# A change to a kernel

A Trainium2 kernel in raw Bass. Each change is traced through the code before it is run; then its result is given, and at the end why.

## The inputs

From the reference program:

~~~python
D_MODEL = 1024
BATCH = 1
SEQ = 512
DEPTH = 1
GRID_W = 64
N_Q_HEADS = 16
N_KV_HEADS = 4
HEAD_DIM = 64
ROPE_THETA = 10000.0
Q_BLOCK = 128
SSD_EXPAND = 2
D_INNER = SSD_EXPAND * D_MODEL
SSD_HEAD_DIM = 64
N_SSD_HEADS = D_INNER // SSD_HEAD_DIM
N_SSD_GROUPS = 4
D_STATE = 128
D_CONV = 5
CHUNK = 128
D_FF = 4 * D_MODEL
EPS = 1e-6
ATTN_Q_DIM = N_Q_HEADS * HEAD_DIM
ATTN_KV_DIM = N_KV_HEADS * HEAD_DIM
CONV_DIM = D_INNER + 2 * N_SSD_GROUPS * D_STATE
D_IN_PROJ = ATTN_Q_DIM + 2 * ATTN_KV_DIM + CONV_DIM + D_INNER + 2 * N_SSD_HEADS + 2 * D_MODEL
DEPTH_2 = 2
N_A = max(1, DEPTH_2 // 2)
N_B = DEPTH_2 - N_A
D_RNN = 1280
RNN_BLOCKS = 10
RNN_BW = D_RNN // RNN_BLOCKS
CONV_WIDTH = 4
LRU_C = 8.0
N_HEADS = 8
QK_NOPE = 128
QK_ROPE = 64
V_DIM = 128
KV_RANK = 256
Q_RANK = 384
ATTN_SCALE = (QK_NOPE + QK_ROPE) ** -0.5
_drawn_inputs = setup_inputs
def setup_inputs(seed=0):
    out = dict(first_inputs(seed))
    for name, value in second_inputs(seed + 1).items():
        if name != "x":
            out[name + "_2"] = value
    return out
def setup_inputs(seed=0):
    import zlib
    import numpy as np
    out = dict(_drawn_inputs(seed))
    spreads = {}
    factors = {'norm1_w': 8.0,
     'norm2_w': 5.822,
     'q_norm_w': 8.0,
     'k_norm_w': 8.0,
     'conv_b': 8.0,
     'ssd_D': 8.0,
     'ssd_norm_w': 8.0,
     'norm_a_2': 4.027,
     'b_rg_2': 8.0,
     'b_ig_2': 8.0,
     'norm_kv_2': 8.0,
     'kv_norm_2': 8.0,
     'norm_b_2': 8.0,
     'q_norm_2': 8.0,
     'final_norm_2': 2.839}
    for name, (base, spread) in spreads.items():
        noise = np.random.default_rng([zlib.crc32(name.encode()), seed]).standard_normal(out[name].shape)
        drawn = base * np.exp(spread * noise) if base else spread * noise
        out[name] = __import__('jax').numpy.asarray(drawn.astype(out[name].dtype))
    for name, factor in factors.items():
        out[name] = (out[name] * factor).astype(out[name].dtype)
    return out
~~~

## The kernel

This version passes the check below. Parts that the changes do not touch are left out, as marked.

~~~python
from contextlib import ExitStack
import concourse.bass as bass
from concourse import mybir
F32 = mybir.dt.float32
F32R = mybir.dt.float32r
BF16 = mybir.dt.bfloat16
ALU = mybir.AluOpType
ACT = mybir.ActivationFunctionType
AX = mybir.AxisListType.X
P = 128
D_MODEL, SEQ = 1024, 512
N_Q, N_KV, HD = 16, 4, 64
# ... lines 13 to 19 left out
KT = D_MODEL // P
NCH = SEQ // P
PAIRS = D_INNER // P
PPG = PAIRS // N_GROUPS
# ... lines 24 to 27 left out
RT = D_RNN // P
# ... lines 29 to 35 left out
SLAB = BPS * P
RAW_RING, RING = 4, 7
# ... lines 38 to 80 left out
def plan():
# ... lines 82 to 132 left out
    for part in range(2):
        for m in range(KT):
            tile(("oa", part, m), RNN_HALF)
# ... lines 136 to 159 left out
TILES, ORDER, N_SLABS = plan()
# ... lines 161 to 175 left out
CONV_AT = {n: q for q, n in enumerate(CONV)}
NORMS = ([("n1", KT), ("ssd", PAIRS)] + [(name, 1) for name in QK] + [("n2", KT), ("na", KT), ("nkv", KT), ("ckv", CKT), ("cq", CQT), ("fin", KT)])
NORM_AT, STAT_AT, _n = {}, {}, 0
for _j, (_name, _w) in enumerate(NORMS):
    NORM_AT[_name], STAT_AT[_name] = _j, (_n, _w)
    _n += _w
TOKEN_NORMS = [name for name, _ in NORMS if name not in QK_AT]
ROOT_AT = {name: j for j, name in enumerate(TOKEN_NORMS)}
POOLED = {"ssd": PAIRS - 1, "n2": KT - 2, "na": KT - 1, "nkv": KT - 1, "fin": KT - 2}
POOL_AT, SUM_AT, SQ_USED, _p, _s = {}, {}, [], 0, 0
for _name, _w in NORMS:
    POOL_AT[_name] = _p
    for _k in range(_w):
        if _name == "n1":
# ... lines 190 to 192 left out
            _p += _k > 0
            SQ_USED.append(("pool", max(_p, POOL_AT[_name] + 1)))
        else:
            _s += 1
            SQ_USED.append(("pe", _s))
    SUM_AT[_name] = _s
ADA_W = 2 * D_MODEL
ADA_G = 3
# ... lines 201 to 206 stand in the diff
LAST_IN_BANK0 = [n for n in TILES if BANK_OF[n][0] == 0 and n in QK_AT or n == ("ga", N_EARLY - 2) and BANK_OF[n][0] == 0][-1]
LAST_TILE = {}
for _name in TILES:
    _, _at, _b = TILES[_name]
    for _s in range(_at // BPS, (_at + _b - 1) // BPS + 1):
        LAST_TILE[_s] = TILES[_name][0]
class Steps:
    def __init__(self, eng, sem):
# ... lines 215 to 218 left out
    def settle(self):
        self.eng.wait_ge(self.sem, self.n)
def build(nc, d):
    with ExitStack() as ctx:
        stack = [ctx]
        def sb(name, shape, dt=F32):
            return stack[-1].enter_context(nc.sbuf_tensor(name, shape, dt))
        def sem(name):
            return ctx.enter_context(nc.semaphore(name))
# ... lines 228 to 233 left out
        raw = [sb(f"w_raw{b}", [P, SLAB]) for b in range(RAW_RING)]
        whi = [sb(f"w_hi{b}", [P, SLAB], F32R) for b in range(RING)]
        wlo = [sb(f"w_lo{b}", [P, SLAB], F32R) for b in range(RING)]
        xF = sb("x_stream", [P, KT, SEQ])
        aH, aL = sb("a_hi", [P, KT, SEQ], F32R), sb("a_lo", [P, KT, SEQ], F32R)
# ... lines 239 to 247 left out
        std, rstd, rs_ssd = sb("std", [P, SEQ]), sb("rstd", [P, SEQ]), sb("rstd_ssd", [P, SEQ])
        roots = sb("roots_by_token", [P, NCH * len(TOKEN_NORMS)])
        ident, trif, trib, ones, blk64 = (cst[:, i * P:(i + 1) * P] for i in range(5))
        identb, mask_kq, mask_qk = (cstb[:, i * P:(i + 1) * P] for i in range(3))
        def col(name, i=0, n=1):
            a = PCOL[name][0] + i
            return prm[:, a:a + n]
        modc, gain1, gain2 = small[:, 0:48], small[:, 48:56], small[:, 56:64]
        csl, cth, eps = small[:, 64:72], small[:, 72:80], small[:, 80:81]
# ... lines 257 to 260 left out
        with Arena():
            ga_early = sb("gates_early", [P, N_EARLY, SEQ])
            with Arena():
                piece = [sb(f"ada_piece{b}", [P, 2, HALF_W]) for b in range(KT)]
# ... lines 265 to 293 left out
            with Arena():
                cH, cL = sb("c_hi", [P, KT, SEQ], F32R), sb("c_lo", [P, KT, SEQ], F32R)
                piece2 = [sb(f"ada2_piece{b}", [P, ADA_W]) for b in range(2)]
                acc2 = [sb(f"ada2_acc{b}", [P, ADA_W]) for b in range(2)]
# ... lines 298 to 308 left out
        with Arena():
            rope2 = (rs_ssd, rstd)
            turned_q = std
# ... lines 312 to 316 left out
            knH, knL, qnH, qnL = ([sb(f"{n}{b}", [P, SEQ], F32R) for b in range(2)]
                                  for n in ("knope_hi", "knope_lo", "qnope_hi", "qnope_lo"))
            vm = sb("v_tok", [P, NCH, VHEADS, V_DIM])
            rstd_kv, gate_x3, den_sum = (sb(n, [P, SEQ]) for n in ("rstd_kv", "gate_third", "prob_sum"))
            G = [t[4], t[5], gate_x3]
            PT2 = sb("probs2", [P, NCH, SEQ])
            ckf = PT2[:, 0:CQT, :]
        bank = [ctx.enter_context(nc.psum_tensor(f"bank{i}", [P, SEQ], F32)) for i in range(8)]
        PST = bank[2]
# ... lines 326 to 333 stand in the diff
        s_in, s_x, s_rope, s_x2, s_out = sem("inputs_in"), [sem(f"x_in{b}") for b in range(2)], sem("rope_in"), sem("x_again"), sem("out_done")
        w_in = [sem(f"slab_in{b}") for b in range(RAW_RING)]
        hi_done, lo_done = sem("slab_hi"), sem("slab_lo")
        gemm_done = sem("tile_done")
        evac = [sem(f"tile_evacuated{b}") for b in range(8)]
        v_step, a_step = sem("vector_step"), sem("scalar_step")
        vec_prep = sem("vector_prep")
        ada_in, ada2_in = ([sem(f"{n}{b}") for b in range(w)] for n, w in (("ada_in", KT), ("ada2_in", 2)))
        ada_acc, ada_red, mod_ready = sem("ada_added"), sem("ada_reduced"), sem("mod_ready")
        c_th, c_ready = sem("silu_c"), sem("silu_c_ready")
        mod_sum, mod_kept, mod_turned, mod1_ready = (sem(n) for n in ("mod1_rows", "mod1_rows_kept", "mod1_turned", "mod1_ready"))
        n1_added = sem("n1_squares_added")
        sq_ready, stat_mm, std_ready, rstd_ready = sem("square"), sem("square_summed"), sem("std"), sem("rstd")
        rows_ready, rows_kept, qk_std, qk_inv = sem("rstd_rows"), sem("rstd_rows_kept"), sem("qk_std"), sem("qk_rstd")
        sq_added = sem("squares_added")
        nfull = sem("normed")
        hiA, hiB, hiC, hiY, hiK, hiX = (sem(f"hi_{n}") for n in "ABCYKX")
        rdyA, rdyB, rdyC, rdyY, rdyK, rdyX = (sem(f"ready_{n}") for n in "ABCYKX")
# ... lines 352 to 385 left out
        def wait_tile(eng, name):
            eng.wait_ge(gemm_done, TILES[name][0] + 1)
# ... lines 388 to 390 left out
        def gb(name):
            return bank[BANK_OF[name][0]]
# ... lines 393 to 398 left out
        block = ctx.enter_context(nc.Block())
        @block.sync
        def _(sp):
            for n, dst in (("prm", prm), ("cst", cst), ("cstb", cstb), ("tb", tbc)):
                src = d[n].partition_broadcast(P) if n == "tb" else d[n]
                sp.dma_start(dst[:, :], src).then_inc(s_in, 16)
            for half in range(2):
                k = slice(half * KT // 2, (half + 1) * KT // 2)
# ... lines 407 to 413 stand in the diff
                for b in range(RAW_RING):
                    sp.wait_ge(lo_done, s0 + (b - RAW_RING + 1))
                    sp.dma_start(raw[b][:, :], d["ws"][bass.ds(s0 + b, 1)].rearrange("o p n -> (o p) n"))\
                        .then_inc(w_in[b], 16)
            for s in range(whole, N_SLABS):
                sp.wait_ge(lo_done, s - RAW_RING + 1)
                sp.dma_start(raw[s % RAW_RING][:, :], d["ws"][s]).then_inc(w_in[s % RAW_RING], 16)
            for m in range(KT):
                sp.wait_ge(fin_ready, m + 1)
                sp.dma_start(d["out"][m], xF[:, m, :]).then_inc(s_out, 16)
            sp.wait_ge(s_out, 16 * KT)
        @block.gpsimd
        def _(pool):
            def fill_attention():
                parts = [(vv[:, :, :, HD:HD + 1], 1.0)]
                parts += [(r32(kH[g][HD:HD + 1, :]), 1.0) for g in range(N_KV)]
                for n, (part, value) in enumerate(parts):
                    nc.gpsimd.memset(part, value).then_inc(fills, 1)
                    pool.wait_ge(fills, n + 1)
            def add_square(norm, k):
                n, step = STAT_AT[norm][0] + k, POOL_AT[norm] + k - 1
                pool.wait_ge(sq_ready, n + 1)
                if k == 1:
                    at = list(POOLED).index(norm)
                    pool.wait_ge(stat_mm, SUM_AT[list(POOLED)[at - 1] if at else "n1"])
# ... lines 439 to 461 left out
            for h in range(N_HEADS):
                last = ("gh", h + 2) if h + 2 < N_HEADS else ("qn", min(h + 1, N_HEADS - 1))
                at = (TILES[last][1] + TILES[last][2] - 1) // BPS + (1 if h + 2 < N_HEADS else RAW_RING)
# ... lines 465 to 473 left out
            def mask_exponents(i):
                for dd in range(2):
                    half, sign = Dm[:, 2 * dd:2 * dd + 2, :].rearrange("p r (c l) -> p (r c) l", c=NCH), 1 - 2 * dd
                    pool.wait_ge(raw_exp, 2 * i + dd + 1)
                    nc.gpsimd.affine_select(half, half, pattern=[[0, 2 * NCH], [sign, P]], compare_op=ALU.is_ge, fill=-1e30,
# ... lines 479 to 485 left out
            def low(n, done):
                b = n % RING
                pool.wait_ge(hi_done, done)
                nc.gpsimd.tensor_tensor(wlo[b][:, :], raw[n % RAW_RING][:, :], r32(whi[b][:, :]), ALU.subtract)\
# ... lines 490 to 516 left out
        def _(act):
# ... lines 518 to 520 left out
            def hi_upto(s):
                while state["hi"] <= min(s, N_SLABS - 1):
                    n = state["hi"]
                    act.wait_ge(w_in[n % RAW_RING], 16 * (n // RAW_RING + 1))
                    if n >= RING:
                        act.wait_ge(gemm_done, LAST_TILE.get(n - RING, 0) + 1)
                    A(whi[n % RING][:, :], raw[n % RAW_RING][:, :], ACT.Copy).then_inc(hi_done, 1)
                    state["hi"] += 1
            def tile_in(name):
                hi_upto(slab_of(name) + AHEAD)
# ... lines 531 to 537 left out
            def root(norm, scale):
                act.wait_ge(stat_mm, SUM_AT[norm])
                A(by_token(norm), PST[:, 0:NCH], ACT.Sqrt, bias=eps, scale=scale).then_inc(std_ready, 1)
            def keep_rows(norm, out):
                act.wait_ge(rows_ready, ROOT_AT[norm] + 1)
                A(out[:, :], PST[:, :], ACT.Copy).then_inc(rows_kept, 1)
            act.wait_ge(s_in, 64)
            act.wait_ge(vec_prep, 1)
            A(cth, col("c", 0, KT), ACT.Tanh, scale=0.5).then_inc(c_th, 1)
            for k in range(KT):
                if k % (KT // 2) == 0:
# ... lines 549 to 565 stand in the diff
                tile_in(name)
                wait_evac(act, name)
                if q >= 2:
                    act.wait_ge(conv_done, q - 1)
                A(t[2 + q % 2][:, :], t[q % 2][:, :], ACT.Tanh).then_inc(conv_th, 1)
            def gate_early(name):
                tile_in(name)
                inc_evac(A(ga_early[:, name[1], :], gb(name)[:, :], ACT.Tanh, scale=0.5), name)
            def z_act(i):
# ... lines 575 to 579 left out
            inc_evac(A(dtF, gb(("dt",))[0:R2, :], ACT.Copy), ("dt",))
# ... lines 581 to 586 left out
            hi_upto(slab_of(("C", 0)) + AHEAD)
# ... lines 588 to 590 left out
            A(csF, YP[0:R2, :], ACT.Copy).then_inc(cs_sb, 1)
# ... lines 592 to 605 left out
            def gated_high(i):
                act.wait_ge(yz_ready, i + 1)
                A(bH[:, i % KT, :], t_yz[i % 2], ACT.Copy, scale=w05[:, i:i + 1]).then_inc(hiB, 1)
                square("ssd", i, t_yz[i % 2], 0.5)
            for i in range(PAIRS):
                g = i // PPG
                if i % PPG == 0:
                    act.wait_ge(bt_done, g + 1)
                    A(BT[:, :, :], STB[:, :], ACT.Copy).then_inc(bt_ev, 1)
# ... lines 615 to 618 left out
                if between(i):
                    hi_upto(slab_of(between(i)[0]) + AHEAD)
                if i == 0:
                    act.wait_ge(lncs_ready, 1)
                for r in range(4):
                    h = (r // 2) * N_SSD + 2 * i + r % 2
                    for c in range(NCH):
                        w = slice(c * P, (c + 1) * P)
                        ins = A(Dm[:, r, w], csB[:, r, w], ACT.Identity, bias=lnCs[:, c, h:h + 1])
# ... lines 628 to 630 left out
                A(XS[2][:, :, :], XT[:, :], ACT.Copy).then_inc(x_kept, 1)
# ... lines 632 to 640 left out
                for name in between(i):
# ... lines 642 to 645 left out
                    elif name[0] == "so":
                        hi_upto(slab_of(name) + AHEAD)
# ... lines 648 to 651 left out
            hi_upto(slab_of(("so", N_GROUPS - 1, KT - 1)) + AHEAD)
# ... lines 653 to 656 left out
            def qk_copy(name):
# ... lines 658 to 662 left out
                inc_evac(A(t[j % 2][:, :], gb(name)[:, :], ACT.Copy, scale=col(name[0] + "n")), name)
            def qk_root(name):
# ... lines 665 to 671 left out
                A(out[:, :], PST[:, :], ACT.Sqrt, bias=eps).then_inc(qk_std, 1)
            def max_row(h):
                act.wait_ge(rows_done, h + 1)
                A(qL[h % Q_RING][HD:HD + 1, :], ROW[0:1, :], ACT.Copy, scale=-1.0).then_inc(row_ready, 1)
# ... lines 676 to 695 left out
            def round_pair(u):
                act.wait_ge(turned, u + 1)
                A(bH[:, u, :], OT[:, :], ACT.Copy).then_inc(hiB, 1)
# ... lines 699 to 714 left out
            def ada2_load(p):
                if p >= KT + 2:
                    act.wait_ge(ada_acc, p - KT - 1)
                act.dma_start(piece2[p % 2][:, :], d["ada"][p]).then_inc(ada2_in[p % 2], 16)
# ... lines 719 to 722 left out
            for m in range(KT):
# ... lines 724 to 732 left out
                A(cH[:, m, :], t[4 + m % 2][:, :], ACT.Copy, scale=0.5).then_inc(hiC, 1)
# ... lines 734 to 737 left out
            act.dma_start(xF[:, :, :], d["x"]).then_inc(s_x2, 16)
# ... lines 739 to 743 left out
            for k in range(KT):
                act.wait_ge(nfull, KT + k + 1)
                A(aH[:, k, :], t[k % 2][:, :], ACT.Identity, bias=modc[:, 3 * KT + k:3 * KT + k + 1]).then_inc(hiA, 1)
            for f in range(FQ):
# ... lines 748 to 755 left out
                for m in range(KT):
                    hi_upto(slab_of(("m2", f, m)) + AHEAD)
                    if f == FQ - 1:
                        wait_evac(act, ("m2", f, m))
                        A(aH[:, m, :], xF[:, m, :], ACT.Copy, scale=col("na", m)).then_inc(hiA, 1)
# ... lines 761 to 764 left out
            def conv_first(n):
# ... lines 766 to 769 left out
                A(xacc[n % XB][:, :], gb(("xb", n))[:, :], ACT.Identity, scale=col("cw2", 3 * RT + n),
                  bias=col("cb2", n)).then_inc(c20, 1)
            def conv_hi(n):
# ... lines 773 to 775 left out
                A(xH[n % XB][:, :], xacc[n % XB][:, :], ACT.Copy).then_inc(hiX, 1)
            def gates(n):
# ... lines 778 to 786 left out
                inc_evac(A(t[4 + n % 2][:, :], gb(("ig", n))[:, :], ACT.Tanh, scale=0.5,
                           bias=hbr[:, RT + n:RT + n + 1]), ("ig", n))
                wait_evac(act, ("rg", n))
                A(t2[:, n, :], t[2][:, :], ACT.Tanh, scale=nsp[:, n:n + 1], bias=nsp[:, n:n + 1]).then_inc(t2_done, 1)
                if n:
                    act.wait_ge(am1_done, n)
                A(t[3][:, :], t[2][:, :], ACT.Exp, scale=nsp2[:, n:n + 1], bias=nsp2[:, n:n + 1]).then_inc(a_exp, 1)
            def roots(first, count):
# ... lines 795 to 803 left out
                for n in range(first, first + count):
                    A(t2[:, n, :], t2[:, n, :], ACT.Identity, bias=ones[:, 0:1]).then_inc(a_full, 1)
# ... lines 806 to 811 left out
            def gate_hi(n):
                act.wait_ge(y2_ready, n + 1)
                dst, ev = (bH[:, n, :], hiB) if n < KT else (yH[n - KT][:, :], hiY)
                A(dst, yF[:, :], ACT.Copy, scale=0.5).then_inc(ev, 1)
# ... lines 816 to 838 left out
            for m in range(KT):
                hi_upto(slab_of(("oa", 1, m)) + AHEAD)
                wait_evac(act, ("oa", 1, m))
                A(aH[:, m, :], xF[:, m, :], ACT.Copy, scale=col("nkv", m)).then_inc(hiA, 1)
# ... lines 843 to 845 left out
            for part in range(2):
                act.dma_start(rope2[part][:, :], d["rope2"][part]).then_inc(rope2_in, 16)
            hi_upto(slab_of(("ck", 0)) + AHEAD)
            for k in range(KT):
# ... lines 850 to 853 left out
                A(bH[:, k, :], xF[:, k, :], ACT.Copy, scale=col("nb", k)).then_inc(hiB, 1)
# ... lines 855 to 866 left out
            for i in range(CKT):
                act.wait_ge(ck_x, i + 1)
                A(ckH[:, i, :], t[i % 2][:, :], ACT.Copy).then_inc(hiK, 1)
# ... lines 870 to 883 left out
            def key_hi(h):
                tile_in(("kn", h))
                A(knH[h % 2][:, :], gb(("kn", h))[:, :], ACT.Copy).then_inc(kn_hi, 1)
            def query_hi(h):
                tile_in(("qn", h))
                A(qnH[h % 2][:, :], gb(("qn", h))[:, :], ACT.Copy).then_inc(qn_hi, 1)
            def max_row2(h):
                act.wait_ge(rows2, h + 1)
                A(qrL[h % 2][QK_ROPE:QK_ROPE + 1, :], M[0][0:1, :], ACT.Copy, scale=-1.0).then_inc(row2, 1)
            def round_head(h):
                act.wait_ge(yb, h + 1)
                A(aH[:, h, :], t[2][:, :], ACT.Copy, scale=0.5).then_inc(hiA, 1)
            for i in range(CQT):
                act.wait_ge(ck_x, CKT + i + 1)
                A(cqH[:, i, :], t[i % 2][:, :], ACT.Copy).then_inc(hiK, 1)
# ... lines 899 to 927 left out
            for m in range(KT):
                hi_upto(slab_of(("ob", m)) + AHEAD)
                wait_evac(act, ("ob", m))
                square("fin", m, xF[:, m, :])
            root("fin", 1.0 / D_MODEL)
        @block.tensor
        def _(pe):
            mm = nc.tensor.matmul
# ... lines 936 to 941 left out
            def weights(name):
                _, at, blocks = TILES[name]
                for n in range(at, at + blocks):
                    if n == at or n % BPS == 0:
                        pe.wait_ge(lo_done, n // BPS + 1)
                    yield n // BPS % RING, (n % BPS) * P
            def split_mm(out, lh, ll, rh, rl, first, last):
                mm(out, lh, rh, start=first, stop=False)
                mm(out, lh, rl, start=False, stop=False)
                return mm(out, ll, rh, start=False, stop=last)
            def feature_tile(name, hi, lo, ready=None, mid=None):
                start(name)
                blocks = TILES[name][2]
                for k, (b, o) in enumerate(weights(name)):
                    if ready:
                        pe.wait_ge(*(ready(k) if callable(ready) else (ready[0], ready[1] + k + 1)))
                    ins = split_mm(gb(name)[:, :], whi[b][:, o:o + P], wlo[b][:, o:o + P], hi(k), lo(k), k == 0,
                                   k == blocks - 1)
                    if mid and k == blocks // 2 - 1:
                        mid()
                ins.then_inc(gemm_done, 1)
            def tile_pair(names, hi, lo, ready):
# ... lines 964 to 966 left out
                for k, parts in enumerate(zip(*(weights(name) for name in names))):
                    pe.wait_ge(*ready(k))
                    for name, (b, o) in zip(names, parts):
                        ins = split_mm(gb(name)[:, :], whi[b][:, o:o + P], wlo[b][:, o:o + P], hi(k), lo(k), k == 0,
                                       k == blocks - 1)
                        if k == blocks - 1:
                            ins.then_inc(gemm_done, 1)
            def in_a(k):
                return aH[:, k, :]
            def in_a_lo(k):
                return aL[:, k, :]
# ... lines 978 to 981 left out
            def sum_squares(src, first, last):
                for c in range(NCH):
                    ins = mm(PST[:, c:c + 1], src[:, c * P:(c + 1) * P], ones[:, 0:1], start=(first and c == 0),
# ... lines 985 to 996 left out
            def qk_stat(name):
# ... lines 998 to 1003 left out
                mm(PST[:, :], blk64, sq[n % 2][:, :], start=True, stop=True).then_inc(stat_mm, 1)
            def rows(norm):
                pe.wait_ge(rstd_ready, ROOT_AT[norm] + 1)
                r = by_token(norm)
                for c in range(NCH):
                    ins = nc.tensor.transpose(PST[:, c * P:(c + 1) * P], r[:, c:c + 1].broadcast_to([P, P]), ident)
                ins.then_inc(rows_ready, 1)
            def ada_reduce(src, j):
                pe.wait_ge(ada_acc, KT * j)
                if j > 1:
                    pe.wait_ge(mod_ready, j - 1)
# ... lines 1015 to 1050 stand in the diff
            ins.then_inc(dt_turned, 1)
            feature_tile(("B", 0), in_a, in_a_lo)
            feature_tile(("C", 0), in_a, in_a_lo)
            pe.wait_ge(a_ready, 1)
            for c in range(NCH):
                for dd, tri in ((0, trif), (1, trib)):
                    r = slice(dd * N_SSD, (dd + 1) * N_SSD)
                    mm(STB[:, c * R2 + dd * N_SSD:c * R2 + (dd + 1) * N_SSD], tri, aT[:, c, r], start=True, stop=True)
                    mm(YP[r, c * P:(c + 1) * P], aT[:, c, r], tri, start=True, stop=True)
                ins = mm(STF[:, c * R2:(c + 1) * R2], ones, aT[:, c, :], start=True, stop=True)
            ins.then_inc(cs_done, 1)
            feature_tile(("xs", 0), in_a, in_a_lo)
            feature_tile(("z", 0), in_a, in_a_lo)
            pe.wait_ge(decb, 1)
            pe.wait_ge(tot_e, 1)
            def mixer_tile(name, mid=None):
                if name[0] != "so":
                    feature_tile(name, in_a, in_a_lo)
                    return
                half = name[1] % 2 * PPG
                feature_tile(name, lambda k: bH[:, half + k, :], lambda k: bL[:, half + k, :], (rdyB, PPG * name[1]), mid)
            for i in range(PAIRS):
# ... lines 1073 to 1077 left out
                for c in range(NCH):
                    ins = nc.tensor.transpose(XT[:, c * P:(c + 1) * P], xsF[i % 2][:, c * P:(c + 1) * P], ident)
                ins.then_inc(xt_done, 1)
                if pg == 0:
# ... lines 1082 to 1085 left out
                    for c in range(NCH):
                        ins = nc.tensor.transpose(STB[:, c * P:(c + 1) * P], BF[g % 2][:, c * P:(c + 1) * P], ident)
                    ins.then_inc(bt_done, 1)
                    for c in range(NCH):
                        w = slice(c * P, (c + 1) * P)
                        ins = mm(STF[:, w], BF[g % 2][:, w], CF[g % 2][:, w], start=True, stop=True)
# ... lines 1092 to 1101 left out
                for c in range(NCH - 1):
                    mm(STF[:, c * P:(c + 1) * P], BT[:, c, :], XS[0][:, c, :], start=True, stop=True)
                    ins = mm(STB[:, c * P:(c + 1) * P], BT[:, c + 1, :], XS[1][:, c + 1, :], start=True, stop=True)
# ... lines 1105 to 1113 left out
                halves = [slice(hh * HD, (hh + 1) * HD) for hh in range(2)]
                for c in range(NCH):
                    w = slice(c * P, (c + 1) * P)
                    for hh, hp in enumerate(halves):
                        mm(YP[hp, w], XS[2][:, c, hp], Dm[:, hh, w], start=True, stop=False)
                    if c:
                        for hh, hp in enumerate(halves):
                            ins = mm(YP[hp, w], prev[:, 0, c - 1, hp], Ex[:, hh, w], start=False, stop=(c == NCH - 1))
                    if c < NCH - 1:
                        for hh, hp in enumerate(halves):
                            ins = mm(YP[hp, w], prev[:, 1, c, hp], Ex[:, 2 + hh, w], start=False, stop=True)
                ins.then_inc(y_done, 1)
            pe.wait_ge(nfull, KT)
# ... lines 1127 to 1129 left out
            def value_tiles():
                blk = list(weights(("v", 0)))
                for c in range(NCH):
                    start(("v", c))
                    for k in range(KT):
                        b, o = blk[KVT * k]
                        ins = split_mm(gb(("v", c))[:, 0:W2], aH[:, k, c * P:(c + 1) * P], aL[:, k, c * P:(c + 1) * P],
                                       whi[b][:, o:o + W2], wlo[b][:, o:o + W2], k == 0, k == KT - 1)
                    ins.then_inc(gemm_done, 1)
# ... lines 1139 to 1156 left out
            def scores(h, c):
# ... lines 1158 to 1166 left out
                mm(S[n % 2][:, :], kH[g][:, w], qL[b][:, :], start=False, stop=True).then_inc(qk_done, 1)
# ... lines 1168 to 1248 left out
            for kind, n in RNN_STEPS:
# ... lines 1250 to 1252 left out
                elif (kind, n) == ("xb", 0):
                    pe.wait_ge(nfull, 2 * KT)
# ... lines 1255 to 1285 left out
            def values_tiles(g):
                w4 = VHEADS * V_DIM
                blk = list(weights(("vh", g, 0)))
                for c in range(NCH):
# ... lines 1290 to 1296 left out
                    ins.then_inc(gemm_done, 1)
# ... lines 1298 to 1305 left out
            def scores_for_max2(h, i):
# ... lines 1307 to 1323 left out
                mm(M[i % 2][:, w], identb, mask_qk, start=False, stop=True).then_inc(mxd2, 1)
# ... lines 1325 to 1329 left out
            def scores2(h):
                b = h % 2
                pe.wait_ge(row2, h + 1)
                for c in range(NCH):
# ... lines 1334 to 1341 left out
                    mm(S[n % 2][:, w], identb, mask_kq, start=False, stop=True).then_inc(qk2, 1)
            def values2(h, c):
# ... lines 1344 to 1347 left out
                mm(OP[:, q], vm[:, c, h % VHEADS, :], PT2[:, c, q], start=(c == 0), stop=(c == NCH - 1)).then_inc(pv2, 1)
            def denominator(h):
# ... lines 1350 to 1353 left out
                mm(DEN[:, P:SEQ], ones, den_sum[:, P:SEQ], start=True, stop=True).then_inc(den_done, 1)
# ... lines 1355 to 1360 left out
            feature_tile(("gh", 1), in_b, in_b_lo)
# ... lines 1362 to 1366 left out
            for h in range(N_HEADS):
                scores2(h)
                if h + 1 < N_HEADS:
# ... lines 1370 to 1373 left out
                    if h + 2 < N_HEADS:
                        feature_tile(("gh", h + 2), in_b, in_b_lo)
# ... lines 1376 to 1386 left out
            tile_pair((("ob", 0), ("ob", 1)), in_a, in_a_lo, lambda k: (rdyA, 4 * KT + k + 1))
            for m in range(2, KT):
                feature_tile(("ob", m), in_a, in_a_lo)
# ... lines 1390 to 1393 left out
        def _(ve):
# ... lines 1395 to 1399 left out
            v(V.tensor_scalar(w05, col("ssdn", 0, PAIRS), 0.5, None, ALU.mult))
            V.tensor_scalar(hbr, prm[:, PCOL["brg"][0]:PCOL["brg"][0] + 2 * RT], 0.5, None, ALU.mult).then_inc(vec_prep, 1)
            V.scalar_tensor_tensor(lt[:, 0:RT], col("lam", 0, RT), -1.0, col("lam", 0, RT), ALU.mult, ALU.min)\
                .then_inc(lam_e, 1)
            ve.wait_ge(c_th, 1)
            v(V.tensor_scalar(csl, cth, 0.5, 0.5, ALU.mult, ALU.add))
            v.settle()
            V.tensor_tensor(csl, csl, col("c", 0, KT), ALU.mult).then_inc(c_ready, 1)
            ve.wait_ge(c_ready, 1)
            def ada_add(p, into):
# ... lines 1410 to 1412 left out
                if k == 0:
                    V.tensor_scalar(into[:, :], src[:, :], csl[:, 0:1], None, ALU.mult).then_inc(ada_acc, 1)
                else:
                    ve.wait_ge(ada_acc, p - KT)
                    V.scalar_tensor_tensor(into[:, :], src[:, :], csl[:, k:k + 1], into[:, :], ALU.mult,
                                           ALU.add).then_inc(ada_acc, 1)
            def ada_finish(j):
                ve.wait_ge(ada_red, j)
                w = slice(2 * KT * j, 2 * KT * (j + 1))
                V.tensor_tensor(modc[:, w], ADA[:, 0:2 * KT], col("bada", 2 * KT * j, 2 * KT), ALU.add)\
# ... lines 1423 to 1427 left out
            def wait_rows(norm):
                ve.wait_ge(rows_ready, ROOT_AT[norm] + 1)
            def norm_split(n0, gain, hi, lo, hi_sem, hi0, rdy, shift=None):
# ... lines 1431 to 1438 left out
                for k in range(KT):
# ... lines 1440 to 1442 left out
                    V.scalar_tensor_tensor(t[k % 2][:, :], xF[:, k, :], gain(k), PST[:, :], ALU.mult, ALU.mult)\
                        .then_inc(nfull, 1)
# ... lines 1445 to 1447 left out
            def gain_low(norm, k, lo, hi, hi_sem, hi0, rdy):
                ve.wait_ge(hi_sem, hi0 + k + 1)
                V.scalar_tensor_tensor(lo[:, k, :], xF[:, k, :], col(norm, k), r32(hi[:, k, :]), ALU.mult, ALU.subtract)\
                    .then_inc(rdy, 1)
            for k in range(1, KT):
                ve.wait_ge(sq_ready, k + 1)
                if k > 1:
                    ve.wait_ge(n1_added, k - 1)
# ... lines 1456 to 1481 stand in the diff
                v(V.reciprocal(p, p))
                v.settle()
                v(V.scalar_tensor_tensor(z, e, 2.0, p, ALU.mult, ALU.mult))
                v.settle()
                v(V.scalar_tensor_tensor(z2, z, 0.25, z, ALU.mult, ALU.mult))
                v.settle()
                v(V.tensor_scalar(p, z2, 1.0 / (2 * LOG_TERMS + 1), None, ALU.mult))
                v.settle()
                for k in range(LOG_TERMS - 1, 0, -1):
                    v(V.scalar_tensor_tensor(p, p, 1.0 / (2 * k + 1), z2, ALU.add, ALU.mult))
                    v.settle()
                v(V.scalar_tensor_tensor(p, p, 1.0, z, ALU.add, ALU.mult))
                v.settle()
            def conv_taps(name):
# ... lines 1496 to 1501 left out
                v.settle()
                for n, j in enumerate((0, 1, 3, 4)):
                    sh = j - 2
                    o = slice(max(0, -sh), SEQ - max(0, sh))
                    s = slice(max(0, sh), SEQ + min(0, sh))
                    ins = V.scalar_tensor_tensor(out[:, o], src[:, s], cwh[:, j * 24 + i:j * 24 + i + 1], out[:, o],
                                                 ALU.mult, ALU.add)
                    if n < 3:
                        v(ins)
                        v.settle()
# ... lines 1512 to 1526 left out
            bias = tbc[:, None, 0:R2].broadcast_to([P, NCH, R2])
            v(V.tensor_tensor(dtT[:, :, :], psum, bias, ALU.add))
            v.settle()
# ... lines 1530 to 1533 left out
            v.settle()
            V.tensor_scalar(lnT[:, :, :], dtT[:, :, :], 1e-37, None, ALU.max).then_inc(dt_floor, 1)
            ve.wait_ge(sp_e, 2)
            V.scalar_tensor_tensor(aT[:, :, :], dtT[:, :, :], -1.0, tbc[:, None, R2:2 * R2].broadcast_to([P, NCH, R2]),
# ... lines 1538 to 1543 left out
            v.settle()
# ... lines 1545 to 1552 left out
            v.settle()
            conv_silu(("xs", 0))
            z_gate(0)
            def so_evac(name):
                _, g, m = name
                wait_tile(ve, name)
                if g == 0:
                    inc_evac(V.tensor_copy(xF[:, m, :], gb(name)[:, :]), name)
                else:
                    inc_evac(V.tensor_tensor(xF[:, m, :], xF[:, m, :], gb(name)[:, :], ALU.add), name)
# ... lines 1563 to 1567 left out
            for i in range(PAIRS):
# ... lines 1569 to 1573 left out
                for n, (buf, tab, dd) in enumerate(((XS[0], wS, 0), (XS[1], wS, 1))):
                    h0 = dd * N_SSD + 2 * i
                    ins = V.tensor_tensor(buf[:, :, :].rearrange("p c (h d) -> p c h d", h=2), xt,
                                          tab[:, :, h0:h0 + 2, None].broadcast_to([P, NCH, 2, HD]), ALU.mult)
# ... lines 1578 to 1630 left out
                V.scalar_tensor_tensor(yz, yz, col("ssdD", i), YP[:, :], ALU.mult, ALU.add).then_inc(y_ev, 1)
# ... lines 1632 to 1644 left out
            def qk_inverse(name):
                ve.wait_ge(qk_std, QK_AT[name] + 1)
                V.reciprocal(rstd[:, :], std[:, :]).then_inc(qk_inv, 1)
# ... lines 1648 to 1683 left out
            def share(h):
# ... lines 1685 to 1693 left out
                V.tensor_tensor(out, o[:, :, 0:HD], inv[:, :, None].broadcast_to([P, NCH, HD]), ALU.mult).then_inc(o_ev, 1)
# ... lines 1695 to 1738 left out
            for m in range(KT):
# ... lines 1740 to 1754 left out
                V.tensor_tensor(out[:, :], out[:, :], xF[:, m, :], ALU.add).then_inc(mrg, 1)
# ... lines 1756 to 1804 left out
            ve.wait_ge(rdyA, 3 * KT)
# ... lines 1806 to 2002 left out
            def split_head(h):
                ve.wait_ge(hiA, 4 * KT + h + 1)
                V.scalar_tensor_tensor(aL[:, h, :], t[2][:, :], 0.5, r32(aH[:, h, :]), ALU.mult, ALU.subtract)\
                    .then_inc(rdyA, 1)
                ve.wait_ge(rdyA, 4 * KT + h + 1)
# ... lines 2008 to 2015 left out
            for h in range(N_HEADS):
# ... lines 2017 to 2031 left out
                v.settle()
# ... lines 2033 to 2041 left out
            for m in range(KT):
                V.scalar_tensor_tensor(xF[:, m, :], xF[:, m, :], col("fin", m), PST[:, :], ALU.mult, ALU.mult)\
                    .then_inc(fin_ready, 1)
def kernel(x, c, w_ada, b_ada, norm1_w, norm2_w, w_in, q_norm_w, k_norm_w, conv_w, conv_b, A_log, dt_bias, ssd_D,
# ... lines 2046 to 2049 left out
    import numpy as np
    import concourse.bacc as bacc
    from concourse.bass_utils import run_bass_kernel_spmd
    f32 = np.float32
    def arr(a):
        return np.asarray(a, f32)
    w_in, w_in_b, w_in_a = arr(w_in)[0], arr(w_in_b_2)[0], arr(w_in_a_2)[0]
    w_so, w_wa, w_wo = arr(w_ssd_out)[0], arr(w_attn_out)[0], arr(w_o)[0]
    w_m1, w_m2, w_oa, w_ob = arr(w_mlp1)[0], arr(w_mlp2)[0], arr(w_out_a_2)[0], arr(w_out_b_2)[0]
    w_rg, w_ig, w_dkv = arr(w_rg_2)[0], arr(w_ig_2)[0], arr(w_dkv_2)
    w_uk, w_uv, w_uq = arr(w_uk_2), arr(w_uv_2), arr(w_uq_2)[0]
# ... lines 2061 to 2072 left out
    turn_order = np.arange(QK_ROPE).reshape(2, 2, HR // 2).transpose(1, 0, 2).ravel()
    def matrix(name):
        kind, i = name[0], name[1] if len(name) > 1 else 0
        return {
            "dt": lambda: np.pad(cols(w_in, o_dt, 0, 2 * N_SSD), ((0, 0), (0, P - 2 * N_SSD))), "B": lambda: cols(w_in, o_B, i),
            "C": lambda: cols(w_in, o_C, i), "xs": lambda: cols(w_in, o_xs, i), "z": lambda: cols(w_in, o_z, i),
            "so": lambda: cols(w_so[PPG * P * i:PPG * P * (i + 1)], 0, name[2]),
            "k": lambda: cols(w_in, o_k, i), "v": lambda: cols(w_in, o_v, 0, N_KV * HD), "q": lambda: cols(w_in, 0, i),
            "ga": lambda: cols(w_in, o_ga, i), "gs": lambda: cols(w_in, o_gs, i), "wa": lambda: cols(w_wa, 0, i),
# ... lines 2082 to 2085 left out
            "kr": lambda: np.pad(w_dkv[:, KV_RANK:][:, turn_order], ((0, 0), (0, P - QK_ROPE))), "cq": lambda: cols(w_in_b, 0, i),
            "qr": lambda: np.concatenate([w_uq[:, h, QK_NOPE:][:, turn_order] for h in (2 * i, 2 * i + 1)], axis=1), "kn": lambda: w_uk[:, i],
            "qn": lambda: w_uq[:, i, :QK_NOPE], "vh": lambda: w_uv[:, VHEADS * i:VHEADS * (i + 1)].reshape(KV_RANK, VHEADS * V_DIM), "gh": lambda: cols(w_in_b, Q_RANK, i),
            "ob": lambda: cols(w_ob, 0, i)}[kind]()
    stream = np.zeros((P, N_SLABS * SLAB), f32)
    at = 0
    for name, blocks in ORDER:
        if name != "pad":
            w = matrix(name)
            stream[:, at:at + blocks * P] = w.reshape(-1, P, w.shape[1]).transpose(1, 0, 2).reshape(P, -1)
        at += blocks * P
    stream = np.ascontiguousarray(stream.reshape(P, N_SLABS, SLAB).transpose(1, 0, 2))
    def feat(a):
        return arr(a).reshape(-1, P).T
    vectors = {
        "norm1": feat(norm1_w), "norm2": feat(norm2_w), "qn": feat(np.tile(arr(q_norm_w).ravel(), P // HD)),
        "kn": feat(np.tile(arr(k_norm_w).ravel(), P // HD)), "cw": feat(conv_w), "cb": feat(conv_b),
        "ssdD": feat(np.repeat(arr(ssd_D).ravel(), HD)), "ssdn": feat(ssd_norm_w), "na": feat(norm_a_2),
        "cw2": feat(conv_w_2), "cb2": feat(conv_b_2), "brg": feat(b_rg_2), "big": feat(b_ig_2),
        "lam": feat(lru_lambda_2), "nkv": feat(norm_kv_2), "kvn": feat(kv_norm_2), "nb": feat(norm_b_2),
        "qn2": feat(q_norm_2), "fin": feat(final_norm_2), "bada": feat(b_ada), "c": feat(c)}
    prm = np.ascontiguousarray(np.concatenate([vectors[n] for n, _ in _PRM], axis=1))
    r, s = np.arange(P)[:, None], np.arange(P)[None, :]
    blk = (r // HD == s // HD) / HD
    cst = np.concatenate([r == s, r <= s, r >= s, np.ones((P, P)), blk], axis=1).astype(f32)
    cstb = np.concatenate([r == s, np.where(s >= r, 0.0, -1e30), np.where(s <= r, 0.0, -1e30)], axis=1)
    cstb = cstb.astype(ml_dtypes.bfloat16)
    tok = np.arange(SEQ, dtype=f32)
    dim = np.arange(P) % HD
    half = HD // 2
    freq = 10000.0 ** (-2.0 * (dim % half % (half // 2)) / half)
    pos = np.where((dim < half)[:, None], tok[None] // 64, tok[None] % 64)
    ang = (pos.astype(f32) * freq[:, None].astype(f32)).astype(np.float64)
    sign = np.where(dim % half < half // 2, -1.0, 1.0)[:, None]
    rope1 = np.ascontiguousarray(np.stack([np.cos(ang), sign * np.sin(ang)], axis=1).astype(f32))
    dim = np.tile(turn_order, P // QK_ROPE)
    freq = 10000.0 ** (-2.0 * (dim % HR) / QK_ROPE)
# ... lines 2123 to 2134 stand in the diff
         for n, a in inputs.items()}
    d["cs"] = nc.dram_tensor("cs_scratch", (2 * N_SSD, SEQ), F32, kind="Internal").ap()
    d["out"] = nc.dram_tensor("out", (KT, P, SEQ), F32, kind="ExternalOutput").ap()
    build(nc, d)
    res = run_bass_kernel_spmd(nc, [inputs], core_ids=[0])
    out = np.asarray(res.results[0]["out"]).reshape(D_MODEL, SEQ)
    return np.ascontiguousarray(out.T)[None]
~~~

## The check

Each version is built for the chip and then run in the instruction-level simulator with its race detector on. The run must end, and the outputs must be finite and agree with the reference within bounds. A version can fail by a data race, a semaphore race, a deadlock, NaN or inf, wrong values, a read of memory that it has not written, or a refusal by the build. The simulator fills memory that was never written with NaN and refuses most reads of bytes that still belong to an earlier tile.

## Change 1, to the kernel above

~~~diff
--- before.py
+++ after.py
@@ -201,6 +201,9 @@
 HALF_W = ADA_W // 2
 ROW_GROUPS = 4
 ROW_W = HALF_W // ROW_GROUPS
+PART_W = HALF_W // 4
+PART_KT = PART_W // P
+N_PARTS = 4
 SWAP = [i ^ 16 for i in range(32)]
 def slab_of(name):
     return TILES[name][1] // BPS
@@ -326,8 +329,11 @@
         XT, STF, STB, YP = bank[3:7]
         M, S, OP, DEN = bank[3:5], bank[5:7], bank[7], bank[4]
         ADA = bank[7]
-        MOD_ROWS, MOD_TURNED = bank[3:5], (bank[7], bank[6])
-        mod_rows = std[:, :].rearrange("p (h n) -> p h n", h=2)
+        SCALE_ROWS, SCALE_TURNED = bank[3], bank[7]
+        SHIFT_ROWS, SHIFT_TURNED = bank[4:6], (bank[6], bank[7])
+        scale_rows = std[:, 0:ROW_W]
+        shift_rows = [std[:, (q + 2) % 4 * P:((q + 2) % 4 + 1) * P] for q in range(N_PARTS)]
+        shift_turned = [SHIFT_TURNED[q % 2][:, (2 * (q % 2) + q // 2) * P:(2 * (q % 2) + q // 2 + 1) * P] for q in range(N_PARTS)]
         ROW, OQ, OT = bank[0], (bank[7], bank[1]), bank[2]
         zth = [t[4][:, :], t[5][:, :]]
         t_yz = [xsF[0][:, :], xsF[1][:, :]]
@@ -407,7 +413,9 @@
                 sp.dma_start(xF[:, k, :], d["x"][:, k, :]).then_inc(s_x[half], 16)
             for p in range(KT):
                 sp.dma_start(piece[p][:, :, :], d["ada"][p].rearrange("p (k n) -> p k n", k=2)).then_inc(ada_in[p], 16)
-            for s in range(RAW_RING):
+                if p == KT // 2:
+                    sp.dma_start(raw[0][:, :], d["ws"][0]).then_inc(w_in[0], 16)
+            for s in range(1, RAW_RING):
                 sp.dma_start(raw[s][:, :], d["ws"][s]).then_inc(w_in[s], 16)
             whole = (N_SLABS - RAW_RING + 1) // RAW_RING * RAW_RING
             with sp.Fori(RAW_RING, whole, RAW_RING) as s0:
@@ -549,17 +557,28 @@
                     act.wait_ge(s_x[k // (KT // 2)], 16)
                 square("n1", k, xF[:, k, :])
             root("n1", 1.0 / D_MODEL)
-            def keep_mod_rows(half):
-                act.wait_ge(mod_sum, half + 1)
-                A(mod_rows[:, half, :], MOD_ROWS[half][:, 0:ROW_W], ACT.Copy).then_inc(mod_kept, 1)
+            def keep_mod_rows(n):
+                act.wait_ge(mod_sum, n + 1)
+                if n == 0:
+                    ins = A(scale_rows, SCALE_ROWS[:, 0:ROW_W], ACT.Copy)
+                else:
+                    if n == 3:
+                        act.wait_ge(mod_turned, 1)
+                    ins = A(shift_rows[n - 1], SHIFT_ROWS[(n - 1) % 2][:, 0:P], ACT.Copy)
+                ins.then_inc(mod_kept, 1)
             keep_mod_rows(0)
+            keep_mod_rows(1)
             hi_upto(0)
-            keep_mod_rows(1)
-            hi_upto(1)
-            act.wait_ge(mod1_ready, 2)
-            for k in range(KT):
-                act.wait_ge(nfull, k + 1)
-                A(aH[:, k, :], xF[:, k, :], ACT.Identity, bias=modc[:, k:k + 1]).then_inc(hiA, 1)
+            keep_mod_rows(2)
+            for q in range(N_PARTS):
+                act.wait_ge(mod1_ready, q + 2)
+                for k in range(q * PART_KT, (q + 1) * PART_KT):
+                    act.wait_ge(nfull, k + 1)
+                    A(aH[:, k, :], xF[:, k, :], ACT.Identity, bias=modc[:, k:k + 1]).then_inc(hiA, 1)
+                if q + 3 <= N_PARTS:
+                    keep_mod_rows(q + 3)
+                if q + 3 == N_PARTS:
+                    hi_upto(1)
             hi_upto(2)
             def conv_act(name):
                 q = CONV_AT[name]
@@ -1015,36 +1034,66 @@
                 for b in range(ADA_W // P):
                     ins = mm(ADA[:, b:b + 1], src[:, b * P:(b + 1) * P], ones[:, 0:1], start=True, stop=True)
                 ins.then_inc(ada_red, 1)
-            def mod_piece(p):
-                half, q = p // (KT // 2), p % (KT // 2)
+            def scale_piece(p):
                 pe.wait_ge(ada_in[p], 16)
                 for kk in range(2):
-                    k = 2 * q + kk
+                    k = 2 * p + kk
                     for j in range(ROW_GROUPS):
                         r = slice(j * P // ROW_GROUPS, (j + 1) * P // ROW_GROUPS)
-                        ins = mm(MOD_ROWS[half][r, 0:ROW_W], csl[:, k:k + 1].broadcast_to([P, P // ROW_GROUPS]),
+                        ins = mm(SCALE_ROWS[r, 0:ROW_W], csl[:, k:k + 1].broadcast_to([P, P // ROW_GROUPS]),
                                  piece[p][:, kk, j * ROW_W:(j + 1) * ROW_W], start=(k == 0), stop=(k == KT - 1))
-                if q == KT // 2 - 1:
+                if p == KT // 2 - 1:
                     ins.then_inc(mod_sum, 1)
-            def turn_mod_rows(half):
-                pe.wait_ge(mod_kept, half + 1)
+            def shift_part(q):
+                p = KT // 2 + q
+                pe.wait_ge(ada_in[p], 16)
+                if q >= 2:
+                    pe.wait_ge(mod_kept, q)
+                part = piece[p][:, :, :].rearrange("p h (k n) -> p (h k) n", n=PART_W)
+                for k in range(KT):
+                    for j in range(PART_KT):
+                        r = slice(j * P // PART_KT, (j + 1) * P // PART_KT)
+                        ins = mm(SHIFT_ROWS[q % 2][r, 0:P], csl[:, k:k + 1].broadcast_to([P, P // PART_KT]),
+                                 part[:, k, j * P:(j + 1) * P], start=(k == 0), stop=(k == KT - 1))
+                ins.then_inc(mod_sum, 1)
+            def turn_scale():
+                pe.wait_ge(mod_kept, 1)
                 for b in range(ROW_W // P):
-                    ins = nc.tensor.transpose(MOD_TURNED[half][:, b * P:(b + 1) * P], mod_rows[:, half, b * P:(b + 1) * P], ident)
+                    ins = nc.tensor.transpose(SCALE_TURNED[:, b * P:(b + 1) * P], scale_rows[:, b * P:(b + 1) * P], ident)
                 ins.then_inc(mod_turned, 1)
+            def turn_shift(q):
+                pe.wait_ge(mod_kept, q + 2)
+                nc.tensor.transpose(shift_turned[q], shift_rows[q], ident).then_inc(mod_turned, 1)
             pe.wait_ge(s_in, 64)
             pe.wait_ge(c_ready, 1)
-            mod_piece(0)
+            scale_piece(0)
             pe.wait_ge(n1_added, KT - 1)
             sum_squares(sq_sum, True, True).then_inc(stat_mm, 1)
-            mod_piece(1)
+            scale_piece(1)
             rows("n1")
-            mod_piece(2)
-            mod_piece(3)
-            turn_mod_rows(0)
-            for p in range(KT // 2, KT):
-                mod_piece(p)
-            turn_mod_rows(1)
-            feature_tile(("dt",), in_a, in_a_lo, (rdyA, 0))
+            scale_piece(2)
+            scale_piece(3)
+            turn_scale()
+            dt_blocks = enumerate(weights(("dt",)))
+            def dt_products(count):
+                for _ in range(count):
+                    k, (b, o) = next(dt_blocks)
+                    pe.wait_ge(rdyA, k + 1)
+                    ins = split_mm(gb(("dt",))[:, :], whi[b][:, o:o + P], wlo[b][:, o:o + P], in_a(k), in_a_lo(k), k == 0,
+                                   k == KT - 1)
+                return ins
+            shift_part(0)
+            turn_shift(0)
+            shift_part(1)
+            turn_shift(1)
+            dt_products(1)
+            shift_part(2)
+            dt_products(1)
+            turn_shift(2)
+            shift_part(3)
+            dt_products(1)
+            turn_shift(3)
+            dt_products(KT - 3).then_inc(gemm_done, 1)
             wait_evac(pe, ("dt",))
             for c in range(NCH):
                 ins = nc.tensor.transpose(XT[:, c * R2:(c + 1) * R2], dtF[:, c * P:(c + 1) * P], ident[0:R2, 0:R2])
@@ -1456,26 +1505,42 @@
                 V.tensor_tensor(sq_sum[:, :], (sq_sum if k > 1 else sq[0])[:, :], sq[k % 2][:, :], ALU.add)\
                     .then_inc(n1_added, 1)
             inverse("n1")
-            def first_mod(half):
-                ve.wait_ge(mod_turned, half + 1)
-                w = (1 - half) * KT
-                turned_rows = MOD_TURNED[half][:, 0:ROW_W].rearrange("p (b j r) -> p j b r", j=ROW_GROUPS, r=P // ROW_GROUPS)[:, :, :, 0]
-                V.tensor_tensor(modc[:, w:w + KT].rearrange("p (j b) -> p j b", j=ROW_GROUPS), turned_rows,
-                                col("bada", w, KT).rearrange("p (j b) -> p j b", j=ROW_GROUPS), ALU.add).then_inc(mod1_ready, 1)
-                ve.wait_ge(mod1_ready, half + 1)
-            first_mod(0)
-            v(V.scalar_tensor_tensor(gain1, modc[:, KT:2 * KT], 1.0, col("norm1", 0, KT), ALU.add, ALU.mult))
-            v.settle()
-            wait_rows("n1")
-            for k in range(KT):
+            def scale_finish():
+                ve.wait_ge(mod_turned, 1)
+                turned_rows = SCALE_TURNED[:, 0:ROW_W].rearrange("p (b j r) -> p j b r", j=ROW_GROUPS, r=P // ROW_GROUPS)[:, :, :, 0]
+                V.tensor_tensor(modc[:, KT:2 * KT].rearrange("p (j b) -> p j b", j=ROW_GROUPS), turned_rows,
+                                col("bada", KT, KT).rearrange("p (j b) -> p j b", j=ROW_GROUPS), ALU.add).then_inc(mod1_ready, 1)
+                ve.wait_ge(mod1_ready, 1)
+            def shift_finish(q):
+                ve.wait_ge(mod_turned, q + 2)
+                w = slice(q * PART_KT, (q + 1) * PART_KT)
+                turned_rows = shift_turned[q].rearrange("p (j r) -> p j r", j=PART_KT)[:, :, 0]
+                V.tensor_tensor(modc[:, w], turned_rows, col("bada", q * PART_KT, PART_KT), ALU.add).then_inc(mod1_ready, 1)
+                ve.wait_ge(mod1_ready, q + 2)
+            def scale_rows_of_x(k):
                 V.scalar_tensor_tensor(xF[:, k, :], xF[:, k, :], gain1[:, k:k + 1], PST[:, :], ALU.mult, ALU.mult)\
                     .then_inc(nfull, 1)
-            first_mod(1)
-            for k in range(KT):
+            def low_a(k):
                 ve.wait_ge(nfull, k + 1)
                 ve.wait_ge(hiA, k + 1)
                 V.scalar_tensor_tensor(aL[:, k, :], xF[:, k, :], modc[:, k:k + 1], r32(aH[:, k, :]), ALU.add, ALU.subtract)\
                     .then_inc(rdyA, 1)
+            scale_finish()
+            v(V.scalar_tensor_tensor(gain1, modc[:, KT:2 * KT], 1.0, col("norm1", 0, KT), ALU.add, ALU.mult))
+            v.settle()
+            wait_rows("n1")
+            for k in range(KT // 2):
+                scale_rows_of_x(k)
+            shift_finish(0)
+            for k in range(KT // 2, KT):
+                scale_rows_of_x(k)
+                if k == KT // 2 + 1:
+                    low_a(0)
+                    low_a(1)
+            for q in range(1, N_PARTS):
+                shift_finish(q)
+                for k in range(q * PART_KT, (q + 1) * PART_KT):
+                    low_a(k)
             def log1p(e, z, z2, p):
                 v(V.tensor_scalar(p, e, 2.0, None, ALU.add))
                 v.settle()
@@ -2123,12 +2188,14 @@
     ang = (tok[None] * freq[:, None].astype(f32)).astype(f32).astype(np.float64)
     sign = np.where(dim < HR, 1.0, -1.0)[:, None]
     rope2 = np.ascontiguousarray(np.stack([np.cos(ang), sign * np.sin(ang)]).astype(f32))
-    first_mod = arr(w_ada)[0][:, :ADA_W].reshape(KT // 2, 2, P, 2, HALF_W).transpose(3, 0, 2, 1, 4)[::-1]
+    first_mod = arr(w_ada)[0][:, :ADA_W]
+    scale_pieces = first_mod[:, HALF_W:].reshape(KT // 2, 2, P, HALF_W).transpose(0, 2, 1, 3).reshape(KT // 2, P, ADA_W)
+    shift_pieces = first_mod[:, :HALF_W].reshape(KT, P, N_PARTS, PART_W).transpose(2, 1, 0, 3).reshape(N_PARTS, P, ADA_W)
     later_mods = arr(w_ada)[0][:, ADA_W:].reshape(KT, P, ADA_G - 1, ADA_W).transpose(2, 0, 1, 3)
     inputs = {
         "prm": prm, "cst": cst, "cstb": cstb, "ws": stream, "rope1": rope1, "rope2": rope2,
         "tb": np.ascontiguousarray(np.concatenate([arr(dt_bias).ravel(), arr(A_log).ravel()])),
-        "ada": np.ascontiguousarray(np.concatenate([first_mod.reshape(KT, P, ADA_W), later_mods.reshape(-1, P, ADA_W)])),
+        "ada": np.ascontiguousarray(np.concatenate([scale_pieces, shift_pieces, later_mods.reshape(-1, P, ADA_W)])),
         "x": np.ascontiguousarray(arr(x)[0].T.reshape(KT, P, SEQ).transpose(1, 0, 2))}
     nc = bacc.Bacc("TRN2", target_bir_lowering=False, num_devices=1, dynamic_dma_scratch_size=1024)
     d = {n: nc.dram_tensor(n, a.shape, BF16 if a.dtype != f32 else F32, kind="ExternalInput").ap()
~~~

### Trace

1. The hunks in diff order.
   - Constants: PART_W = 1024/4 = 256, PART_KT = 2, N_PARTS = 4.
   - PSUM names: scale rows in bank 3, scale turned in bank 7. Shift rows are in banks 4 and 5, shift turned in banks 6 and 7. The kept rows are slices of `std`.
   - SP queue: slab 0 into `raw[0]` moves up behind ada piece 4, on `w_in[0]`.
   - ACT: five row copies (`mod_kept` 1..5), waits on `mod1_ready` up to 5, `hiA` in pairs.
   - PE: `scale_piece`, `shift_part`, two turns, and the dt tile cut into 1+1+1+5 products between them.
   - DVE: `scale_finish`, `shift_finish(q)`, `scale_rows_of_x`, `low_a` in a new order.
   - Host: the eight first ada pieces are laid out again.

2. Host layout. Scale pieces: columns 1024..2047 as (4,2,128,1024), turned to (4,128,2,1024). Piece p, half kk holds k = 2p+kk, which is what `scale_piece` multiplies by `csl[:, k]`. Shift pieces: columns 0..1023 as (8,128,4,256), turned to (4,128,8,256). The kernel reads "p h (k n) -> p (h k) n" with n=256, giving [P,8,256] with h=2, k=4, contiguous in a [P,2,1024] tile. Index k is then the contraction tile, so the layouts agree.

3. Shift arithmetic. In `shift_part(q)`, j=0 writes partitions 0..63 and j=1 writes 64..127, 128 columns each, with the stationary `csl` column broadcast to 64. Row group j, column c holds output q*256+j*128+c. After the transpose, partition c, column 64j holds it. `shift_finish` views "(j r)" with r=64, takes r=0, and adds it into modc[:, 2q:2q+2]. For q=0 that is columns 0,1; for q=3 it is 6,7. Scale: column b*128+32j goes to modc column 8+2j+b, matching rows j*256+b*128. The values come out right. Each DVE add has one PSUM input and one SBUF input, which is legal.

4. Accumulation bits. Does a `start=True` erase another open group? The Trainium skill's PSUM page says a first matmul clears bank × written quadrants. The two shift groups occupy quadrants 0-1 and 2-3; the four scale groups take one quadrant each. Scale sits alone in bank 3. dt products run between parts, never inside one, and the dt bank's assignment is in lines left out. No clear hits an open group in the printed banks.

5. Reuse of `std`. scale_rows is 0:256. shift_rows: q=0 is 256:384, q=1 is 384:512, q=2 is 0:128, q=3 is 128:256. The q=2 copy (n=3) overwrites scale rows that `turn_scale` reads; "if n == 3: act.wait_ge(mod_turned, 1)" precedes it, and n=4 follows on the same queue. Those transposes have therefore finished reading.

6. Reuse of row banks 4 and 5. shift_part(2) rewrites bank 4, last read by keep n=1, which raises `mod_kept` to 2; PE waits for 2. shift_part(3) rewrites bank 5, read by n=2; PE waits for 3. Both are ordered.

7. Can the cycle of waits close? PE: parts 0 and 1 need only pieces; turn 0 needs kept 2, turn 1 needs kept 3. ACT: keeps 0, 1, slab 0, keep 2, with no DVE wait. DVE: scale_finish at turned 1, rows 0..3, shift_finish(0) at turned 2 giving mod1_ready 2. ACT then raises hiA 1,2. DVE scales rows 4,5, then low_a(0), low_a(1), giving rdyA 2.
   - PE takes dt k=0 at rdyA 1, then shift_part(2) giving mod_sum 4. ACT keep(3) waits 4, giving kept 4. PE takes dt k=1, then turn_shift(2) at kept 4.
   - Then shift_part(3) gives mod_sum 5. dt k=2 needs rdyA 3, from low_a(2) after shift_finish(1) at turned 3, with hiA 3 from ACT q=1 at mod1_ready 3. ACT then does keep(4) for kept 5, and `hi_upto(1)`.
   - turn_shift(3) at kept 5 gives turned 5, and the last pairs follow. If dt needs slab 1, that lies in the last five products, after hi_upto(1).
   No deadlock. `weights` waits lazily on lo_done, and gemm_done rises once, at the last dt product. `start` for dt is missing now; its body is left out, and dt appears to be the first tile, so there is no prior owner to wait for.

8. Turned banks. Columns: scale uses bank 7 0:256; q=0 bank 6 0:128; q=1 bank 7 256:384; q=2 bank 6 128:256; q=3 bank 7 384:512. Bytes never overlap, but the PSUM page counts collisions by bank × quadrant, not by address, and every one of these covers all four quadrants.
   - turn_shift(2) against shift_finish(0) in bank 6: kept 4 comes from ACT after "act.wait_ge(mod1_ready, q + 2)" at q=0, that is 2. The read is finished, so this is ordered.
   - turn_shift(3) against shift_finish(1) in bank 7: kept 5 follows mod1_ready 3. Ordered.
   - turn_shift(1) against scale_finish in bank 7: PE waits `mod_kept` 3. That comes from keep(2), behind keep(0), keep(1) and hi_upto(0), whose waits are mod_sum 1,2,3 and w_in[0]. ACT has not yet waited on mod1_ready. On PE, shift_part(0) waits ada_in[4] and shift_part(1) waits ada_in[5]. Nothing there follows from `mod1_ready` 1. The last DVE signal PE took is rstd_ready in rows("n1"), before `turn_scale`.
   So the DVE read of bank 7 in `scale_finish` and the PE write of bank 7 in `turn_shift(1)` have no path between them. The old code put its two turned halves in different banks, 7 and 6.

9. Would they meet in time? DVE stands ready at mod_turned 1 and the read is short, while PE first runs two whole parts and two copies intervene. Overlap in simulated time is unlikely; only a detector that demands an order per bank reports it.

10. Remaining places. `raw[0]` has a first-time writer on the same SP queue; w_in[0] still reaches 16 once before the ring. xF row k is scaled before nfull k+1, and ACT and low_a both wait for that. modc[:, 0:2] is written before the hiA activations through mod1_ready 2. Arena reuse of the pieces: later writers' waits are in lines left out; any that count mod_sum, mod_turned or mod1_ready to 2 would now be early, but none is printed.

11. Weighing. Values, accumulation and waits hold. The only printed defect is the missing order between `turn_shift(1)` writing bank 7 and `scale_finish` reading it, different columns of one bank in the same quadrants. The forecast is a PSUM bank conflict reported as a data race, with real doubt because the timing gap is wide and the bytes are disjoint. If it passes, the riskiest new access is that same write, kept apart by duration alone.

Verdict before the run: it fails with a data race (chance of passing: 46 in 100).

### Result

The version failed with a data race.

~~~text
PsumBankConflict: PSUM bank conflict (core 0): PE WRITE(bank7) and the earlier DVE READ(bank7) both use PSUM bank 7, partitions 0-31, and nothing orders them: the earlier instruction is DVE instruction #16 and engine PE is only synchronized with DVE instructions through #15.
Prior Instruction I-14260 : DVE TensorTensor wait:S[mod1_turned]>=1 out=[dt.float32@small_set+8:[[320, 128], [1, 8]]] in=[dt.float32@bank7_set:[[512, 128], [32, 4], [128, 2]], dt.float32@params_set+319:[[367, 128], [1, 8]]] op=AluOpType.add  update:S[mod1_ready]++1
Current Instruction I-4761 :  PE Matmult wait:S[mod1_rows_kept]>=3 out=[dt.float32@bank7_set+256:[[512, 128], [1, 128]]] in=[dt.float32@consts_set:[[640, 128], [1, 128]], dt.float32@std_set+384:[[512, 128], [1, 128]]] start_tensor_calc=True stop_tensor_calc=True is_transpose=True tile_size=(128, 128) tile_position=(0, 0)  update:S[mod1_turned]++1
~~~

## Trying a fix

Step 8 found it: the read, DVE instruction #16 (I-14260), is the add of `scale_finish`; the write, I-4761 at `mod1_rows_kept` >= 3, is `turn_shift(1)`. PE knows DVE only through #15. PE has to wait for `mod1_ready` 1 before that transpose; turns 2 and 3 are already ordered through `mod_kept`.

~~~diff
--- before.py
+++ after.py
@@ -1064,4 +1064,6 @@
             def turn_shift(q):
                 pe.wait_ge(mod_kept, q + 2)
+                if q == 1:
+                    pe.wait_ge(mod1_ready, 1)
                 nc.tensor.transpose(shift_turned[q], shift_rows[q], ident).then_inc(mod_turned, 1)
             pe.wait_ge(s_in, 64)
~~~

The add of `scale_finish` raises `mod1_ready` to 1, so the bank 7 write now follows that read. No cycle closes: the add needs only `mod_turned` 1, raised earlier on PE by `turn_scale`. The uncounted increments come later on DVE, behind its own wait for 1, so the count is safe. The remaining risk is a hidden fault in the later turns or in the split dt tile, whose `start` body and bank are not printed. Chance of passing: 87 in 100.

The patched version passed the check.

The run confirms that waiting for `mod1_ready` 1 orders the bank 7 write after the read; the patched version was not run on a chip. The patch cures the fault and gives up only the freedom of `turn_shift(1)`, and of what follows it on PE, to start before that read has ended. "needs only `mod_turned` 1" is too narrow: `inverse("n1")` also precedes the add on DVE, but `rows("n1")` takes `rstd_ready` before `turn_scale`, so no cycle closes.

## Why change 1 failed

The deciding rule is the Trainium skill's PSUM page: two engines' accesses are kept apart by bank × quadrant, reads included, whatever the columns. Before the change the two turned halves sat apart, in `(bank[7], bank[6])`, so no second turn wrote the bank that DVE was reading.

On a chip, the skill says overlapping accesses raise `PSUM_COLLISION` and can give the reader wrong data. Whether they would overlap is not run: the 32 matmuls of `shift_part(0)` and `shift_part(1)` lie between the turn of the scale rows and this write, so overlap is unlikely, but nothing forbids it.

The trace in hindsight. The forecast was right, and step 8 decided it.

Step 7 rested partly on left-out lines: the body of `start`, the order in `TILES` and the slab size behind "If dt needs slab 1". Step 4 left the dt bank open and step 10 the Arena waits. The patched version's pass settles these for the simulator, since the patch touches only `turn_shift`. Step 9's doubt is also settled there: the checker demands an order between two engines that share a bank and partitions, even with disjoint columns. Step 8's two ordered pairs, q = 2 and q = 3, recount correctly.

To carry over. When a change packs several results into separate columns of one PSUM bank, check that any two accesses by different engines to the same bank and quadrant are ordered, directly or through another engine; here that is each later PE write after the earlier DVE read. A semaphore showing only that the write's source is ready does not give that order.
